# A change to a kernel

A Trainium2 kernel in Tile for eight cores. Each change is traced through the code before it is run; then its result is given, and at the end why.

## The inputs

From the reference program:

~~~python
D_MODEL = 1024
BATCH = 1
SEQ = 2048
DEPTH = 1
CTX_LEN = 256
GRID_W = 64
HEAD_SIZE = 64
N_HEADS_A = 16
WIDTH_A = N_HEADS_A * HEAD_SIZE
WIDTH_B = D_MODEL
CONV_K = 31
LORA_W = 64
LORA_A = 64
RWKV_COLS = 3 * WIDTH_A + 2 * LORA_W + 2 * LORA_A
IN_COLS = RWKV_COLS + WIDTH_A + 2 * WIDTH_B + WIDTH_B + 2 * D_MODEL
MOD_COLS = 3 * D_MODEL
NORM_EPS = 1e-6
LNX_EPS = 64e-5
LN_EPS = 1e-5
kernel_name = 'bidir_rwkv7_conformer_hybrid_dit'
_first_inputs = setup_float32
_narrow_inputs = setup_float32
~~~

The reference program's inputs, by name, type and shape, before any split over the cores:

~~~text
x: bfloat16 [1, 2048, 1024]
c: bfloat16 [1, 1024]
ctx: bfloat16 [1, 256, 1024]
c_ctx: bfloat16 [1024]
norm_w: bfloat16 [1, 1024]
w_mod: bfloat16 [1, 1024, 3072]
b_mod: bfloat16 [1, 3072]
w_in: bfloat16 [1, 1024, 9472]
mu_shift: bfloat16 [1, 3328]
w0: bfloat16 [1, 2, 1024]
w2: bfloat16 [1, 2, 64, 1024]
a0: bfloat16 [1, 2, 1024]
a2: bfloat16 [1, 2, 64, 1024]
k_k: bfloat16 [1, 1024]
k_a: bfloat16 [1, 1024]
r_k: bfloat16 [1, 16, 64]
lnx_w: bfloat16 [1, 1024]
lnx_b: bfloat16 [1, 1024]
conv_w: bfloat16 [1, 31, 1024]
conv_b: bfloat16 [1, 1024]
cln_w: bfloat16 [1, 1024]
cln_b: bfloat16 [1, 1024]
w_proj_a: bfloat16 [1, 1024, 1024]
w_proj_b: bfloat16 [1, 1024, 1024]
w_out: bfloat16 [1, 1024, 1024]
final_norm_w: bfloat16 [1024]
~~~

## The kernel

This version passes the check below. Parts that the changes do not touch are left out, as marked.

~~~python
from contextlib import ExitStack
import concourse.bass as bass
from concourse import mybir
dt = mybir.dt
AF = mybir.ActivationFunctionType
ALU = mybir.AluOpType
B16, F32, I32 = dt.bfloat16, dt.float32, dt.int32
SH = ("core_a", "core_b", "hbm")
EC = 0.6065306597126334
GROUPS = [list(range(8))]
RW = 3072
GA, U0, G0, GB, MA, MB = 3328, 4352, 5376, 6400, 7424, 8448
def input_shard_spec():
    return {
        "ctx": (None, SH, None),
        "w_mod": (None, None, SH), "b_mod": (None, SH),
        "w0": (None, None, SH), "a0": (None, None, SH),
        "w2": (None, None, None, SH), "a2": (None, None, None, SH),
        "k_k": (None, SH), "k_a": (None, SH), "r_k": (None, SH, None),
        "lnx_w": (None, SH), "lnx_b": (None, SH),
        "conv_w": (None, None, SH), "conv_b": (None, SH),
    }
def kernel(tc, ins, outs):
    nc = tc.nc
    V, S, P, PE, SP = nc.vector, nc.scalar, nc.gpsimd, nc.tensor, nc.sync
    pid = nc.partition_id()
    HS = [slice(0, 64), slice(64, 128)]
    es = ExitStack()
    with es:
        per = es.enter_context(tc.sbuf_pool(name="per", bufs=1))
        mm = es.enter_context(tc.psum_pool(name="mm", bufs=2))
        sc = es.enter_context(tc.psum_pool(name="sc", bufs=4))
        chp = es.enter_context(tc.psum_pool(name="chp", bufs=2))
        def psm(shape=(128, 512), d=F32):
            return mm.tile(list(shape), d, name="psm", tag="mm")
        def pss(shape=(128, 512), d=F32):
            return sc.tile(list(shape), d, name="pss", tag="sc")
        def newton(pool, x, shape, tag):
            y = pool.tile(shape, F32, name="nwy", tag=tag + "y")
            t = pool.tile(shape, F32, name="nwt", tag=tag + "t")
            V.tensor_scalar(out=y[:].bitcast(I32), in0=x.bitcast(I32), scalar1=-0.5, scalar2=1597463007.0, op0=ALU.mult, op1=ALU.add)
            for _ in range(3):
                V.tensor_tensor(out=t[:], in0=y[:], in1=y[:], op=ALU.mult)
                V.scalar_tensor_tensor(out=t[:], in0=t[:], scalar=-0.5, in1=x, op0=ALU.mult, op1=ALU.mult)
                V.scalar_tensor_tensor(out=y[:], in0=t[:], scalar=1.5, in1=y[:], op0=ALU.add, op1=ALU.mult)
            return y
        RS = tc.sbuf_pool(name="rs", bufs=1, side="right")
        rs_ = RS.__enter__()
        A = tc.sbuf_pool(name="pa", bufs=1)
        pa = A.__enter__()
        wm = pa.tile([128, 8, 384], B16, name="wm")
        SP.dma_start(out=wm[:], in_=ins["w_mod"][0].rearrange("(k p) c -> p k c", p=128))
        vr = pa.tile([84, 128], B16, name="vr")
        row = lambda ap: ap.rearrange("(r c) -> r c", c=128)
        S.dma_start(out=vr[68:76, :], in_=row(ins["c"][0]))
        S.dma_start(out=vr[76:84, :], in_=row(ins["c_ctx"][:]))
        S.dma_start(out=vr[0:8, :], in_=row(ins["norm_w"][0]))
        xo = per.tile([128, 2, 1024], B16, name="xo")
        SP.dma_start(out=xo[:, 0, :], in_=ins["x"][0, bass.ds(pid * 128, 128), :])
        SP.dma_start(out=xo[:, 1, :], in_=ins["x"][0, bass.ds(pid * 128 + 1024, 128), :])
        co = pa.tile([32, 1024], B16, name="co")
        S.dma_start(out=co[:], in_=ins["ctx"][0])
        wlow = pa.tile([128, 8, 256], B16, name="wlow")
        SP.dma_start(out=wlow[:], in_=ins["w_in"][0, :, RW:RW + 256].rearrange("(k p) c -> p k c", p=128))
        S.dma_start(out=vr[8:16, :], in_=row(ins["cln_w"][0]))
        S.dma_start(out=vr[16:24, :], in_=row(ins["cln_b"][0]))
        S.dma_start(out=vr[24:26, :], in_=ins["a0"][0])
# ... lines 68 to 74 left out
        bmt = pa.tile([128, 384], B16, name="bmt")
        V.memset(bmt[:], 0.0)
        P.dma_start(out=bmt[0:1, :], in_=ins["b_mod"][:, :])
        w2p = per.tile([128, 2, 128], B16, name="w2p")
        a2p = per.tile([128, 2, 128], B16, name="a2p")
        w0t = per.tile([128, 256], B16, name="w0t")
# ... lines 81 to 83 left out
        for d in range(2):
            P.dma_start(out=w2p[HS[d], d, :], in_=ins["w2"][0, d])
            P.dma_start(out=a2p[HS[d], d, :], in_=ins["a2"][0, d])
        P.dma_start(out=w0t[0:1, :], in_=ins["w0"][0].rearrange("d c -> (d c)").unsqueeze(0))
        wh = pa.tile([128, 6, 8, 128], B16, name="wh")
        for j, off in enumerate((0, 1024, 2048, G0, U0, GA)):
            SP.dma_start(out=wh[:, j], in_=ins["w_in"][0, :, bass.ds(pid * 128 + off, 128)].rearrange("(k p) c -> p k c", p=128))
        ident = per.tile([128, 128], B16, name="ident")
        P.memset(ident[:], 0.0)
        P.affine_select(out=ident[:], in_=ident[:], compare_op=ALU.not_equal, fill=1.0, base=0, pattern=[[-1, 128]], channel_multiplier=1)
        one = pa.tile([128, 128], B16, name="one")
        V.memset(one[:], 1.0)
        tri = {}
        for nm, step, op in (("Us", 1, ALU.is_gt), ("Ui", 1, ALU.is_ge), ("Ls", -1, ALU.is_gt), ("Li", -1, ALU.is_ge)):
            t = pa.tile([128, 128], B16, name="tri" + nm)
            P.affine_select(out=t[:], in_=one[:], compare_op=op, fill=0.0, base=0, pattern=[[step, 128]], channel_multiplier=-step)
            tri[nm] = t
        mA = [per.tile([128, 128], B16, name=f"mA{d}") for d in range(2)]
        mN = [per.tile([128, 64], B16, name=f"mN{d}") for d in range(2)]
        TI = [per.tile([128, 128], B16, name=f"TI{d}") for d in range(2)]
        TS = [per.tile([128, 128], B16, name=f"TS{d}") for d in range(2)]
        I1 = per.tile([128, 64], B16, name="I1")
        I2 = per.tile([128, 64], F32, name="I2")
        J1 = per.tile([128, 128], B16, name="J1")
        J2 = per.tile([128, 2], B16, name="J2")
        CM = per.tile([128, 128], B16, name="CM")
        for t in TI + TS + [J1, J2]:
            V.memset(t[:], 0.0)
        for h in range(2):
            hs = HS[h]
            for d, (a, r, n) in enumerate((("Us", "Ui", "Ls"), ("Ls", "Ls", "Us"))):
                V.tensor_copy(out=mA[d][hs, 0:64], in_=tri[a][hs, hs])
                V.tensor_copy(out=mA[d][hs, 64:128], in_=tri[r][hs, hs])
                V.tensor_copy(out=mN[d][hs, :], in_=tri[n][hs, hs])
            for d, (i, s) in enumerate((("Ui", "Us"), ("Li", "Ls"))):
                V.tensor_copy(out=TI[d][hs, hs], in_=tri[i][hs, hs])
                V.tensor_copy(out=TS[d][hs, hs], in_=tri[s][hs, hs])
            V.tensor_copy(out=I1[hs, :], in_=ident[hs, hs])
            V.tensor_scalar(out=I2[hs, :], in0=ident[hs, hs], scalar1=2.0, scalar2=None, op0=ALU.mult)
            V.memset(J1[hs, hs], 1.0)
            V.memset(J2[hs, h:h + 1], 1.0)
        V.scalar_tensor_tensor(out=CM[:], in0=J1[:], scalar=-1.0 / 64, in1=ident[:], op0=ALU.mult, op1=ALU.add)
        ON = per.tile([128, 128], B16, name="ON")
        V.memset(ON[:], 1.0 / 1024)
        orow = per.tile([128, 128], B16, name="orow")
        V.memset(orow[:], 0.0)
        V.memset(orow[0:1, :], 1.0)
        vps = pss([128, 84], B16)
        PE.transpose(vps[:], vr[:], ident[0:84, 0:84])
        vec = per.tile([128, 84], F32, name="vec")
        V.tensor_copy(out=vec[:], in_=vps[:])
        nw, clw, clb = vec[:, 0:8], vec[:, 8:16], vec[:, 16:24]
        mu = vec[:, 32:37]
        omu = per.tile([128, 5], F32, name="omu")
        V.tensor_scalar(out=omu[:], in0=mu, scalar1=-1.0, scalar2=1.0, op0=ALU.mult, op1=ALU.add)
        dv = per.tile([128, 8], F32, name="dv")
        V.tensor_scalar(out=dv[:, 0:2], in0=vec[:, 24:26], scalar1=0.5, scalar2=None, op0=ALU.mult)
        V.tensor_scalar(out=dv[:, 2:3], in0=vec[:, 27:28], scalar1=0.5, scalar2=None, op0=ALU.mult)
        V.tensor_scalar(out=dv[:, 3:4], in0=vec[:, 27:28], scalar1=-0.5, scalar2=1.0, op0=ALU.mult, op1=ALU.add)
        V.tensor_scalar(out=dv[:, 4:5], in0=vec[:, 26:27], scalar1=-1.0, scalar2=None, op0=ALU.mult)
        V.tensor_scalar(out=dv[:, 5:6], in0=vec[:, 29:30], scalar1=0.5, scalar2=None, op0=ALU.mult)
        cw = per.tile([128, 31], F32, name="cw")
        V.tensor_scalar(out=cw[:], in0=vec[:, 37:68], scalar1=0.5, scalar2=None, op0=ALU.mult)
        Jrk = per.tile([128, 128], B16, name="Jrk")
        V.tensor_scalar(out=Jrk[:], in0=J1[:], scalar1=vec[:, 28:29], scalar2=None, op0=ALU.mult)
        cth = pa.tile([128, 16], F32, name="cth")
        S.activation(out=cth[:], in_=vec[:, 68:84], func=AF.Tanh, scale=0.5)
        csil = pa.tile([128, 8, 2], B16, name="csil")
        csf = pa.tile([128, 16], F32, name="csf")
        V.scalar_tensor_tensor(out=csf[:], in0=cth[:], scalar=1.0, in1=vec[:, 68:84], op0=ALU.add, op1=ALU.mult)
        V.tensor_scalar(out=csil[:].rearrange("p k w -> p w k"), in0=csf[:].rearrange("p (w k) -> p w k", w=2), scalar1=0.5, scalar2=None, op0=ALU.mult)
        mps = psm([128, 6])
        for j in range(3):
            for k in range(8):
                PE.matmul(mps[:, 2 * j:2 * j + 2], lhsT=wm[:, k, 128 * j:128 * j + 128], rhs=csil[:, k, :], start=(k == 0), stop=False)
            PE.matmul(mps[:, 2 * j:2 * j + 2], lhsT=bmt[:, 128 * j:128 * j + 128], rhs=one[:, 0:2], start=False, stop=True)
        modl = pa.tile([128, 6], F32, name="modl")
        V.tensor_copy(out=modl[:], in_=mps[:])
        moda = per.tile([128, 8, 6], F32, name="moda")
# ... lines 163 to 167 left out
        msc = per.tile([128, 2, 8], F32, name="msc")
        for w in range(2):
            V.scalar_tensor_tensor(out=msc[:, w, :], in0=mod[:, 8:16, w], scalar=1.0, in1=nw, op0=ALU.add, op1=ALU.mult)
        ssq = pa.tile([128, 3], F32, name="ssq")
        V.memset(ssq[:], 1024.0)
        junk = pa.tile([128, 1024], B16, name="junk")
        srcs = (xo[:, 0, :], xo[:, 1, :], co[:])
        for i, src in enumerate(srcs):
            n = 32 if i == 2 else 128
            S.activation(out=junk[0:n, :], in_=src, func=AF.Square, accum_out=ssq[0:n, i:i + 1])
        V.tensor_scalar(out=ssq[:], in0=ssq[:], scalar1=1.0 / 1024, scalar2=1e-6, op0=ALU.mult, op1=ALU.add)
        rstd = newton(pa, ssq[:], [128, 3], "n0")
        pay = per.tile([128, 10, 2, 128], B16, name="pay")
        payc = pa.tile([128, 10, 32], B16, name="payc")
        for i in (2, 0, 1):
            n = 32 if i == 2 else 128
            xs = pa.tile([128, 1024], B16, name=f"xs{i}")
            V.tensor_scalar(out=xs[0:n, :], in0=srcs[i], scalar1=rstd[0:n, i:i + 1], scalar2=None, op0=ALU.mult)
            tp = pss([128, 8, 128], B16)
            for k in range(8):
                PE.transpose(tp[:, k, 0:n], xs[0:n, 128 * k:128 * k + 128], ident[0:n, 0:n])
            xt = pa.tile([128, 8, 128], B16, name=f"xt{i}")
# ... lines 190 to 199 left out
        hc = pa.tile([128, 10, 8, 32], B16, name="hc")
        hx = [pa.tile([128, 10, 8, 128], B16, name=f"hx{b}") for b in range(2)]
# ... lines 202 to 214 left out
        XPN, XSN = 34 * 66 + 260, 32 * 66 + 256
        XPs = [pa.tile([128, XPN], B16, name=f"XP{i}") for i in range(2)]
        for t in XPs:
            P.memset(t[:], 0.0)
        def project(j, evac):
            pc = psm([128, 256])
            for k in range(8):
                PE.matmul(pc[:], lhsT=wh[:, j, k, :], rhs=hc[:, k].rearrange("p r t -> p (r t)"), start=(k == 0), stop=(k == 7))
            evac(-1, pc)
            project_x(j, evac)
        def project_x(j, evac):
            for g in range(4):
                px = psm()
                rhs = hx[g // 2][:, :, 4 * (g % 2):4 * (g % 2) + 4, :]
                for k in range(8):
                    PE.matmul(px[:], lhsT=wh[:, j, k, :], rhs=rhs[:, k].rearrange("p r t -> p (r t)"), start=(k == 0), stop=(k == 7))
                evac(g, px)
        def shift_mix(XP, j, out):
            XS = pa.tile([128, XSN], B16, name="XS", tag="XS", bufs=2)
# ... lines 234 to 249 left out
        lw0 = pa.tile([128, 2304], B16, name="lw0")
        tw = rs_.tile([128, 2304], B16, name="tw")
        lw1 = rs_.tile([128, 2304], B16, name="lw1")
        rt = per.tile([128, 2304], B16, name="rt")
        kt_ = rs_.tile([128, 2304], B16, name="kt_")
        vt_ = per.tile([128, 2304], B16, name="vt_")
        c0 = 34 * 66 + 2
        def fill(XP):
            def evac(g, ps):
                if g < 0:
                    S.copy(out=XP[:, c0:c0 + 256], in_=ps[:])
                else:
                    o = XP[:, 66 * (1 + 8 * g):66 * (9 + 8 * g)].rearrange("p (r c) -> p r c", c=66)[:, :, 0:64]
                    S.copy(out=o, in_=ps[:].rearrange("p (r c) -> p r c", c=64))
            return evac
        for j, out in ((0, lw0), (1, lw1)):
            XP = XPs[j]
# ... lines 267 to 270 left out
            shift_mix(XP, 3 + j, out)
        S.activation(out=tw[:], in_=lw0[:], func=AF.Tanh)
        for n, (j, out) in enumerate(((1, kt_), (0, rt), (2, vt_))):
            project(j, fill(XPs[n % 2]))
            shift_mix(XPs[n % 2], j, out)
        ksq = pa.tile([128, 2304], B16, name="ksq")
        nkk = rs_.tile([128, 2304], B16, name="nkk")
        S.activation(out=ksq[:], in_=kt_[:], func=AF.Square, scale=vec[:, 26:27])
        kss = pss([128, 36])
        for tb in range(18):
            PE.matmul(kss[:, 2 * tb:2 * tb + 2], lhsT=ksq[:, 128 * tb:128 * tb + 128], rhs=J2[:], start=True, stop=True)
        ksf = pa.tile([128, 36], F32, name="ksf")
        V.tensor_scalar(out=ksf[:], in0=kss[:], scalar1=1e-24, scalar2=None, op0=ALU.max)
        kinv = newton(pa, ksf[:], [128, 36], "n1")
        kib = pa.tile([128, 36, 64], B16, name="kib")
        V.tensor_copy(out=kib[:], in_=kinv[:].unsqueeze(2).to_broadcast([128, 36, 64]))
        V.tensor_scalar(out=nkk[:], in0=kt_[:], scalar1=dv[:, 4:5], scalar2=None, op0=ALU.mult)
        for g in range(5):
            t0, nb = (0, 2) if g == 0 else (256 + 512 * (g - 1), 4)
            bp = pss([128, 128 * nb])
            for i in range(nb):
                tb = t0 // 128 + i
                PE.matmul(bp[:, 128 * i:128 * i + 128], lhsT=kib[:, 2 * tb:2 * tb + 2, :].rearrange("p a b -> p (a b)"), rhs=ident[:], start=True, stop=True)
            V.tensor_tensor(out=nkk[:, t0:t0 + 128 * nb], in0=nkk[:, t0:t0 + 128 * nb], in1=bp[:], op=ALU.mult)
        sga = per.tile([128, 2048], B16, name="sga")
        tg = pa.tile([128, 2048], B16, name="tg")
        zp = per.tile([128, 2048 + 32], B16, name="zp")
        P.memset(zp[:], 0.0)
        def ev_g(g, ps):
            S.activation(out=tg[:, 512 * g:512 * g + 512], in_=ps[:], func=AF.Tanh, scale=0.5)
        def ev_u(g, ps):
            V.scalar_tensor_tensor(out=zp[:, 15 + 512 * g:15 + 512 * g + 512], in0=tg[:, 512 * g:512 * g + 512], scalar=1.0, in1=ps[:], op0=ALU.add, op1=ALU.mult)
        def ev_ga(g, ps):
            t = pa.tile([128, 512], B16, name="tga", tag="tga", bufs=2)
            S.activation(out=t[:], in_=ps[:], func=AF.Tanh, scale=0.5)
            V.scalar_tensor_tensor(out=sga[:, 512 * g:512 * g + 512], in0=t[:], scalar=1.0, in1=ps[:], op0=ALU.add, op1=ALU.mult)
        project_x(3, ev_g)
        project_x(4, ev_u)
        project_x(5, ev_ga)
        A.__exit__(None, None, None)
        pb = es.enter_context(tc.sbuf_pool(name="pb", bufs=1, reuse_waits="tile"))
        RB = tc.sbuf_pool(name="rb", bufs=1, side="right", reuse_waits="tile")
        rb_ = RB.__enter__()
        R_ = tc.sbuf_pool(name="tr", bufs=2, side="right")
        tr = R_.__enter__()
        Mt = rb_.tile([128, 2, 36, 64], B16, name="Mt")
        Zs = rb_.tile([128, 2, 36, 64], B16, name="Zs")
        Qs = pb.tile([128, 2, 32, 64], B16, name="Qs")
        Sa = pb.tile([128, 2, 36, 64], B16, name="Sa")
        Y0 = pb.tile([128, 32, 64], B16, name="Y0")
        vt = pb.tile([128, 36, 64], B16, name="vt")
        Gt = pb.tile([128, 2, 36], F32, name="Gt")
        bv = pb.tile([128, 2048], B16, name="bv")
        proc = [list(range(36)), [3, 2, 1, 0] + list(range(35, 3, -1))]
        slot = [{c: i for i, c in enumerate(proc[d])} for d in range(2)]
        def batch(d, c0_, nch):
            t0, n, x = 64 * c0_, 64 * nch, c0_ >= 4
            sl = slice(t0, t0 + n)
            T = lambda nm, shape, dd=B16: tr.tile(shape, dd, name=nm, tag=nm)
            bc = lambda ap, m=nch: ap.unsqueeze(1).to_broadcast([128, m, ap.shape[1]])
            zt = pss([128, n])
            for i in range(n // 128):
                o = zt[:, 128 * i:128 * i + 128]
                PE.matmul(o, lhsT=tw[:, t0 + 128 * i:t0 + 128 * i + 128], rhs=w2p[:, d, :], start=True, stop=False)
                PE.matmul(o, lhsT=orow[:], rhs=w0t[:, 128 * d:128 * d + 128], start=False, stop=True)
            th = T("th", [128, n], F32)
            S.activation(out=th[:], in_=zt[:], func=AF.Tanh, scale=0.5)
            sg = T("sg", [128, n])
            V.tensor_scalar(out=sg[:], in0=th[:], scalar1=0.5, scalar2=0.5, op0=ALU.mult, op1=ALU.add)
            pi, px = pss([128, n]), pss([128, n])
            for i in range(n // 128):
                bl = slice(128 * i, 128 * i + 128)
                PE.matmul(pi[:, bl], lhsT=sg[:, bl], rhs=TI[d][:], start=True, stop=True)
                PE.matmul(px[:, bl], lhsT=sg[:, bl], rhs=TS[d][:], start=True, stop=True)
            einv, eex = T("einv", [128, n]), T("eex", [128, n])
            S.activation(out=einv[:], in_=pi[:], func=AF.Exp, scale=EC)
            S.activation(out=eex[:], in_=px[:], func=AF.Exp, scale=-EC)
            er = eex
            if d == 0 and x:
                er = T("er", [128, n])
                S.activation(out=er[:], in_=pi[:], func=AF.Exp, scale=-EC)
            last = 63 if d == 0 else 0
            S.activation(out=Gt[:, d, c0_:c0_ + nch], in_=pi[:].rearrange("p (c t) -> p c t", t=64)[:, :, last], func=AF.Exp, scale=-EC)
            ap_ = pss([128, n])
            PE.matmul(ap_[:], lhsT=a2p[:, d, :], rhs=lw1[:, sl], start=True, stop=True)
            ta = T("ta", [128, n])
            S.activation(out=ta[:], in_=ap_[:], func=AF.Tanh, scale=0.5, bias=dv[:, d:d + 1])
            q, an = T("q", [128, n]), T("an", [128, n])
            V.tensor_scalar(out=q[:], in0=ta[:], scalar1=dv[:, 2:3], scalar2=dv[:, 3:4], op0=ALU.mult, op1=ALU.add)
            V.tensor_scalar(out=an[:], in0=ta[:], scalar1=-0.5, scalar2=-0.5, op0=ALU.mult, op1=ALU.add)
            kd, b = T("kd", [128, n]), T("b", [128, n])
            P.tensor_tensor(out=kd[:], in0=kt_[:, sl], in1=q[:], op=ALU.mult)
            P.tensor_tensor(out=b[:], in0=nkk[:, sl], in1=an[:], op=ALU.mult)
            kx, bx = T("kx", [128, n]), T("bx", [128, n])
            V.tensor_tensor(out=kx[:], in0=kd[:], in1=einv[:], op=ALU.mult)
            V.tensor_tensor(out=bx[:], in0=b[:], in1=einv[:], op=ALU.mult)
            AR = T("AR", [128, nch, 2, 64])
            v3 = lambda ap: ap.rearrange("p (c t) -> p c t", t=64)
            V.tensor_tensor(out=AR[:, :, 0, :], in0=v3(nkk[:, sl]), in1=v3(eex[:]), op=ALU.mult)
            if x:
                V.tensor_tensor(out=AR[:, :, 1, :], in0=v3(rt[:, sl]), in1=v3(er[:]), op=ALU.mult)
            if (d == 0 and c0_ < 20) or (d == 1 and c0_ >= 20):
                vp = pss([128, nch, 64], B16)
                for c in range(nch):
                    for hs in HS:
                        PE.transpose(vp[hs, c, :], vt_[hs, t0 + 64 * c:t0 + 64 * c + 64], ident[hs, hs])
                V.tensor_copy(out=vt[:, c0_:c0_ + nch, :], in_=vp[:])
            if d == 0:
                if x:
                    rkd = T("rkd", [128, n])
                    P.tensor_tensor(out=rkd[:], in0=rt[:, sl], in1=kd[:], op=ALU.mult)
                    bp = pss([128, n])
                    PE.matmul(bp[:], lhsT=Jrk[:], rhs=rkd[:], start=True, stop=True)
                    V.tensor_tensor(out=bv[:, t0 - 256:t0 - 256 + n], in0=bp[:], in1=vt_[:, sl], op=ALU.mult)
            RWt, bk = T("RWt", [128, nch, 128]), T("bk", [128, 2, nch, 64])
            pt = pss([128, 2, nch, 64], B16)
            for c in range(nch):
                for hs in HS:
                    cs = slice(64 * c, 64 * c + 64)
                    PE.transpose(pt[hs, 0, c, :], bx[hs, cs], ident[hs, hs])
                    PE.transpose(pt[hs, 1, c, :], kx[hs, cs], ident[hs, hs])
            V.tensor_copy(out=bk[:], in_=pt[:])
            pt2 = pss([128, nch, 64], B16)
            for c in range(nch):
                for hs in HS:
                    PE.transpose(pt2[hs, c, :], AR[hs, c, 0, :], ident[hs, hs])
            V.tensor_copy(out=RWt[:, :, 64:128], in_=pt2[:])
            w = 128 if x else 64
            Ab, Ak = T("Ab", [128, nch, 128]), T("Ak", [128, nch, 128])
            for dst, src in ((Ab, bx), (Ak, kx)):
                for c4 in range(0, nch, 4):
                    pp = pss([128, 4, 128])
                    for c in range(4):
                        for hs in HS:
                            PE.matmul(pp[hs, c, 0:w], lhsT=src[hs, 64 * (c4 + c):64 * (c4 + c) + 64], rhs=AR[hs, c4 + c, 0:w // 64, :].rearrange("p a t -> p (a t)"), start=True, stop=True)
                    V.tensor_tensor(out=dst[:, c4:c4 + 4, 0:w], in0=pp[:, :, 0:w], in1=bc(mA[d][:, 0:w], 4), op=ALU.mult)
            pn = pss([128, nch, 64])
            for c in range(nch):
                for hs in HS:
                    PE.matmul(pn[hs, c, :], lhsT=AR[hs, c, 0, :], rhs=bx[hs, 64 * c:64 * c + 64], start=True, stop=True)
            Nm = T("Nm", [128, nch, 64])
            V.tensor_tensor(out=Nm[:], in0=pn[:], in1=bc(mN[d][:]), op=ALU.mult)
            Am, At, X = T("Am", [128, nch, 64]), T("At", [128, nch, 64]), T("X", [128, nch, 64])
            P.tensor_tensor(out=X[:], in0=bc(I1[:]), in1=Nm[:], op=ALU.add)
            P.tensor_tensor(out=At[:], in0=bc(I1[:]), in1=Ab[:, :, 0:64], op=ALU.subtract)
            P.tensor_tensor(out=Am[:], in0=bc(I1[:]), in1=Nm[:], op=ALU.subtract)
            for it in range(5):
                pe_ = pss([128, nch, 64])
                rhs = At if it % 2 == 0 else Am
                for c in range(nch):
                    for hs in HS:
                        PE.matmul(pe_[hs, c, :], lhsT=X[hs, c, :], rhs=rhs[hs, c, :], start=True, stop=True)
                E_ = T("E", [128, nch, 64])
                V.tensor_tensor(out=E_[:], in0=bc(I2[:]), in1=pe_[:], op=ALU.subtract)
                px2 = pss([128, nch, 64])
                for c in range(nch):
                    for hs in HS:
                        PE.matmul(px2[hs, c, :], lhsT=X[hs, c, :], rhs=E_[hs, c, :], start=True, stop=True)
                X = T("X", [128, nch, 64])
                S.copy(out=X[:], in_=px2[:])
            pv = pss([128, nch, 64])
            for c in range(nch):
                for hs in HS:
                    PE.matmul(pv[hs, c, :], lhsT=Ak[hs, c, 0:64], rhs=vt[hs, c0_ + c, :], start=True, stop=True)
            S.copy(out=RWt[:, :, 0:64], in_=pv[:])
            XT = T("XT", [128, nch, 128])
            for c4 in range(0, nch, 4):
                pp = pss([128, 4, 128])
                for c in range(4):
                    for hs in HS:
                        PE.matmul(pp[hs, c, :], lhsT=X[hs, c4 + c, :], rhs=RWt[hs, c4 + c, :], start=True, stop=True)
                S.copy(out=XT[:, c4:c4 + 4, :], in_=pp[:])
            pm = pss([128, nch, 64])
            for c in range(nch):
                for hs in HS:
                    PE.matmul(pm[hs, c, :], lhsT=XT[hs, c, 64:128], rhs=bk[hs, 0, c, :], start=True, stop=True)
            V.tensor_tensor(out=Mt[:, d, c0_:c0_ + nch, :], in0=bc(I1[:]), in1=pm[:], op=ALU.add)
            pz = pss([128, nch, 64])
            for c in range(nch):
                for hs in HS:
                    PE.matmul(pz[hs, c, :], lhsT=bk[hs, 0, c, :], rhs=XT[hs, c, 0:64], start=True, stop=False)
                    PE.matmul(pz[hs, c, :], lhsT=bk[hs, 1, c, :], rhs=vt[hs, c0_ + c, :], start=False, stop=True)
            V.tensor_tensor(out=Zs[:, d, c0_:c0_ + nch, :], in0=pz[:], in1=Gt[:, d, c0_:c0_ + nch].unsqueeze(2).to_broadcast([128, nch, 64]), op=ALU.mult)
            if x:
                pq = pss([128, nch, 64])
                for c in range(nch):
                    for hs in HS:
                        PE.matmul(pq[hs, c, :], lhsT=XT[hs, c, 64:128], rhs=Ab[hs, c, 64:128], start=True, stop=False)
                        PE.matmul(pq[hs, c, :], lhsT=ident[hs, hs], rhs=AR[hs, c, 1, :], start=False, stop=True)
                S.copy(out=Qs[:, d, c0_ - 4:c0_ - 4 + nch, :], in_=pq[:])
                py = pss([128, nch, 64])
                for c in range(nch):
                    for hs in HS:
                        PE.matmul(py[hs, c, :], lhsT=XT[hs, c, 0:64], rhs=Ab[hs, c, 64:128], start=True, stop=False)
                        PE.matmul(py[hs, c, :], lhsT=vt[hs, c0_ + c, :], rhs=Ak[hs, c, 64:128], start=False, stop=True)
                ys = Y0[:, c0_ - 4:c0_ - 4 + nch, :]
                if (d == 0) == (c0_ < 20):
                    S.copy(out=ys, in_=py[:])
                else:
                    V.tensor_tensor(out=ys, in0=ys, in1=py[:], op=ALU.add)
        def chain(d, c0_, nch):
            lo = min(slot[d][c] for c in range(c0_, c0_ + nch))
            for i in range(lo, lo + nch):
                c = proc[d][i]
                if i == 35:
                    continue
                if i == 0:
                    V.tensor_copy(out=Sa[:, d, 1, :], in_=Zs[:, d, c, :])
                    continue
                cp = chp.tile([128, 64], F32, name="cp", tag="cp")
                for hs in HS:
                    PE.matmul(cp[hs, :], lhsT=Mt[hs, d, c, :], rhs=Sa[hs, d, i, :], start=True, stop=True)
                V.scalar_tensor_tensor(out=Sa[:, d, i + 1, :], in0=cp[:], scalar=Gt[:, d, c:c + 1], in1=Zs[:, d, c, :], op0=ALU.mult, op1=ALU.add)
        for d, c0_, nch in ((0, 0, 4), (1, 0, 4), (0, 4, 8), (1, 28, 8), (0, 12, 8), (1, 20, 8), (0, 20, 8), (1, 12, 8), (0, 28, 8), (1, 4, 8)):
            batch(d, c0_, nch)
            chain(d, c0_, nch)
        R_.__exit__(None, None, None)
        zc = rb_.tile([128, 8, 2, 128], B16, name="zc")
        dg = rb_.tile([128, 31, 128], B16, name="dg")
        for i in range(31):
            P.tensor_scalar(out=dg[:, i, :], in0=ident[:], scalar1=cw[:, i:i + 1], scalar2=None, op0=ALU.mult)
        for g in range(4):
            cp = psm()
            for i in range(31):
                PE.matmul(cp[:], lhsT=dg[:, i, :], rhs=zp[:, 512 * g + i:512 * g + i + 512], start=(i == 0), stop=(i == 30))
            S.activation(out=zc[:, 4 * (g % 2):4 * (g % 2) + 4, g // 2, :], in_=cp[:].rearrange("p (s t) -> p s t", t=128), func=AF.Identity, bias=vec[:, 31:32])
        za = pb.tile([128, 8, 2, 128], B16, name="za")
        with tc.collective(replica_groups=GROUPS, shared_outs=[za[:]], sems=1) as cc:
# ... lines 499 to 501 left out
        tmb = pb.tile([128, 3, 8, 256], B16, name="tmb")
        hown = lambda k: pay[:, k].rearrange("p b t -> p (b t)")
        for wi, off in enumerate((GB, MA, MB)):
            for q in range(4):
                tw_ = rb_.tile([128, 8, 256], B16, name="tpw", tag="tpw", bufs=3)
                SP.dma_start(out=tw_[:], in_=ins["w_in"][0, :, off + 256 * q:off + 256 * q + 256].rearrange("(k p) c -> p k c", p=128))
                ps = psm([128, 2, 256])
                for m in range(2):
                    for k in range(8):
                        PE.matmul(ps[:, m, :], lhsT=tw_[:, k, 128 * m:128 * m + 128], rhs=hown(k), start=(k == 0), stop=(k == 7))
                o = tmb[:, wi, 2 * q:2 * q + 2, :]
                S.activation(out=o, in_=ps[:], func=AF.Tanh, scale=0.5)
                if wi == 0:
                    V.scalar_tensor_tensor(out=o, in0=o, scalar=1.0, in1=ps[:], op0=ALU.add, op1=ALU.mult)
# ... lines 516 to 519 left out
        zm = pb.tile([128, 256], B16, name="zm")
        S.copy(out=zm[:], in_=mp[:])
        zmb = zm[:].unsqueeze(1).to_broadcast([128, 8, 256])
        V.tensor_tensor(out=zf, in0=zf, in1=zmb, op=ALU.subtract)
        yb = pb.tile([128, 8, 256], B16, name="yb")
        S.activation(out=yb[:], in_=zf, func=AF.Square)
        vp_ = psm([128, 256])
        for k in range(8):
            PE.matmul(vp_[:], lhsT=ON[:], rhs=yb[:, k, :], start=(k == 0), stop=(k == 7))
        zv = pb.tile([128, 256], F32, name="zv")
        V.tensor_scalar(out=zv[:], in0=vp_[:], scalar1=1e-5, scalar2=None, op0=ALU.add)
        zr = newton(pb, zv[:], [128, 256], "n2")
        zrb = pb.tile([128, 256], B16, name="zrb")
        V.tensor_copy(out=zrb[:], in_=zr[:])
        V.tensor_tensor(out=zf, in0=zf, in1=zrb[:].unsqueeze(1).to_broadcast([128, 8, 256]), op=ALU.mult)
        for k in range(8):
            V.tensor_scalar(out=zf[:, k, :], in0=zf[:, k, :], scalar1=clw[:, k:k + 1], scalar2=clb[:, k:k + 1], op0=ALU.mult, op1=ALU.add)
        S.activation(out=yb[:], in_=zf, func=AF.Tanh, scale=0.5)
        V.scalar_tensor_tensor(out=yb[:], in0=yb[:], scalar=1.0, in1=zf, op0=ALU.add, op1=ALU.mult)
        V.tensor_tensor(out=yb[:], in0=yb[:], in1=tmb[:, 0], op=ALU.mult)
        RB.__exit__(None, None, None)
        RS.__exit__(None, None, None)
        wp = es.enter_context(tc.sbuf_pool(name="wp", bufs=1, side="right", reuse_waits="tile"))
        wpa, wpb, wpo = [wp.tile([128, 8, 1024], B16, name=n, tag=n) for n in ("wpa", "wpb", "wpo")]
        SP.dma_start(out=wpb[:], in_=ins["w_proj_b"][0].rearrange("(k p) c -> p k c", p=128))
        SP.dma_start(out=wpa[:], in_=ins["w_proj_a"][0].rearrange("(k p) c -> p k c", p=128))
        SP.dma_start(out=wpo[:], in_=ins["w_out"][0].rearrange("(k p) c -> p k c", p=128))
        fnw = wp.tile([128, 1024], B16, name="fnw")
        SP.dma_start(out=fnw[:], in_=ins["final_norm_w"][:].partition_broadcast(128))
        gr = wp.tile([128, 1024], F32, name="gr")
        idf = wp.tile([128, 128], F32, name="idf")
        V.tensor_scalar(out=idf[:], in0=ident[:], scalar1=0.5, scalar2=None, op0=ALU.mult)
        gc = wp.tile([128, 8], F32, name="gc")
        V.tensor_copy(out=gc[:], in_=mod[:, 16:24, 0])
        for q in range(2):
            gp = psm()
            for m in range(4):
                PE.matmul(gp[:, 128 * m:128 * m + 128], lhsT=gc[:, 4 * q + m:4 * q + m + 1].to_broadcast([128, 128]), rhs=idf[:], start=True, stop=True)
            S.copy(out=gr[:, 512 * q:512 * q + 512], in_=gp[:])
        mgb = wp.tile([128, 8, 256], B16, name="mgb")
        for q in range(4):
# ... lines 561 to 567 left out
        P1 = wp.tile([128, 2048], B16, name="P1")
        P2 = wp.tile([128, 2048], B16, name="P2")
        V.tensor_scalar(out=P2[:], in0=sga[:], scalar1=dv[:, 5:6], scalar2=None, op0=ALU.mult)
        V.tensor_scalar(out=P1[:], in0=bv[:], scalar1=vec[:, 30:31], scalar2=0.5, op0=ALU.add, op1=ALU.mult)
        V.tensor_tensor(out=P1[:], in0=P1[:], in1=sga[:], op=ALU.mult)
        for hb in (1, 0):
            ya = wp.tile([128, 8, 128], B16, name="ya", tag="ya", bufs=2)
            for gg in ((1, 0) if hb == 0 else (0, 1)):
# ... lines 576 to 583 left out
                yt = wp.tile([128, 512], B16, name="yt", tag="yt", bufs=2)
# ... lines 585 to 587 left out
                yq = wp.tile([128, 512], B16, name="yq", tag="yq", bufs=2)
                S.activation(out=yq[:], in_=pc[:], func=AF.Square)
                yc = wp.tile([128, 512], B16, name="yc", tag="yc", bufs=2)
# ... lines 591 to 594 left out
                vv = wp.tile([128, 8], F32, name="vv", tag="vv", bufs=2)
                V.tensor_scalar(out=vv[:], in0=pv[:].rearrange("p i h -> p (i h)"), scalar1=1.0 / 64, scalar2=64e-5, op0=ALU.mult, op1=ALU.add)
                rs = newton(wp, vv[:], [128, 8], "n3")
                rb = wp.tile([128, 8, 64], B16, name="rb", tag="rb", bufs=2)
# ... lines 599 to 604 left out
            yr = wp.tile([128, 8, 128], B16, name="yr", tag="yr", bufs=2)
# ... lines 606 to 609 left out
            mg = wp.tile([128, 8, 128], B16, name="mg", tag="mg", bufs=2)
            for q in range(2):
# ... lines 612 to 615 left out
                ta_ = wp.tile([128, 4, 128], B16, name="ta_", tag="ta_", bufs=2)
                V.scalar_tensor_tensor(out=ta_[:], in0=tmb[:, 1, 4 * q:4 * q + 4, 128 * hb:128 * hb + 128], scalar=1.0, in1=ps[:], op0=ALU.add, op1=ALU.mult)
                V.tensor_tensor(out=mg[:, 4 * q:4 * q + 4, :], in0=ta_[:], in1=mgb[:, 4 * q:4 * q + 4, 128 * hb:128 * hb + 128], op=ALU.add)
            oo = wp.tile([128, 1024], F32, name="oo", tag="oo", bufs=2)
# ... lines 620 to 625 left out
            jk = wp.tile([128, 1024], B16, name="jk", tag="jk")
            s1 = wp.tile([128, 1], F32, name="s1", tag="s1", bufs=2)
# ... lines 628 to 630 left out
            fin = wp.tile([128, 1024], B16, name="fin", tag="fin", bufs=2)
            V.scalar_tensor_tensor(out=fin[:], in0=oo[:], scalar=r1[:], in1=fnw[:], op0=ALU.mult, op1=ALU.mult)
            of = wp.tile([128, 8, 1024], B16, name=f"of{hb}", tag=("wpb", "of1")[hb])
# ... lines 634 to 639 left out
~~~

## The check

Each version is built for the chip and then run in the instruction-level simulator with its race detector on. The run must end, and the outputs must be finite and agree with the reference within bounds. A version can fail by a data race, a semaphore race, a deadlock, NaN or inf, wrong values, a read of memory that it has not written, or a refusal by the build. The simulator fills memory that was never written with NaN and refuses most reads of bytes that still belong to an earlier tile. Tile gives a tile its slot at its first write; tiles of one tag take their slots in the order in which the code first writes them, while other ready work may be reordered; a deadlock over slots is found when the kernel is built. The race detector takes semaphore waits and drains, with what follows from them, as order. Queue order serves between TensorE's matmuls and transposes, except in the row-tile case below; on another engine it does not order a compute instruction's write after an earlier compute instruction's read, whatever the distance. It also counts as data races, when nothing orders them, two engines on one PSUM bank and 32-partition quadrant, reads included; two matmuls from different row tiles of one tiling mode into one bank and quadrant; and two Pool instructions in which different Q7 cores both read or both write the same 16 partitions, the cores being counted from each operand's start partition. A wait on an engine's compute instruction covers its earlier compute instructions. Most reads of SBUF or PSUM bytes last written under another tensor's name are refused, padding included.

## Change 1, to the kernel above

~~~diff
--- before.py
+++ after.py
@@ -29,8 +29,8 @@
     with es:
         per = es.enter_context(tc.sbuf_pool(name="per", bufs=1))
         mm = es.enter_context(tc.psum_pool(name="mm", bufs=2))
-        sc = es.enter_context(tc.psum_pool(name="sc", bufs=4))
-        chp = es.enter_context(tc.psum_pool(name="chp", bufs=2))
+        sc = es.enter_context(tc.psum_pool(name="sc", bufs=5))
+        chp = es.enter_context(tc.psum_pool(name="chp", bufs=1))
         def psm(shape=(128, 512), d=F32):
             return mm.tile(list(shape), d, name="psm", tag="mm")
         def pss(shape=(128, 512), d=F32):
@@ -104,6 +104,7 @@
         TS = [per.tile([128, 128], B16, name=f"TS{d}") for d in range(2)]
         I1 = per.tile([128, 64], B16, name="I1")
         I2 = per.tile([128, 64], F32, name="I2")
+        NI2 = per.tile([128, 512], B16, name="NI2")
         J1 = per.tile([128, 128], B16, name="J1")
         J2 = per.tile([128, 2], B16, name="J2")
         CM = per.tile([128, 128], B16, name="CM")
@@ -120,6 +121,7 @@
                 V.tensor_copy(out=TS[d][hs, hs], in_=tri[s][hs, hs])
             V.tensor_copy(out=I1[hs, :], in_=ident[hs, hs])
             V.tensor_scalar(out=I2[hs, :], in0=ident[hs, hs], scalar1=2.0, scalar2=None, op0=ALU.mult)
+            V.tensor_scalar(out=NI2[hs, :].rearrange("p (c t) -> p c t", t=64), in0=ident[hs, hs].unsqueeze(1).to_broadcast([64, 8, 64]), scalar1=-2.0, scalar2=None, op0=ALU.mult)
             V.memset(J1[hs, hs], 1.0)
             V.memset(J2[hs, h:h + 1], 1.0)
         V.scalar_tensor_tensor(out=CM[:], in0=J1[:], scalar=-1.0 / 64, in1=ident[:], op0=ALU.mult, op1=ALU.add)
@@ -311,7 +313,7 @@
         pb = es.enter_context(tc.sbuf_pool(name="pb", bufs=1, reuse_waits="tile"))
         RB = tc.sbuf_pool(name="rb", bufs=1, side="right", reuse_waits="tile")
         rb_ = RB.__enter__()
-        R_ = tc.sbuf_pool(name="tr", bufs=2, side="right")
+        R_ = tc.sbuf_pool(name="tr", bufs=1, side="right")
         tr = R_.__enter__()
         Mt = rb_.tile([128, 2, 36, 64], B16, name="Mt")
         Zs = rb_.tile([128, 2, 36, 64], B16, name="Zs")
@@ -323,10 +325,11 @@
         bv = pb.tile([128, 2048], B16, name="bv")
         proc = [list(range(36)), [3, 2, 1, 0] + list(range(35, 3, -1))]
         slot = [{c: i for i, c in enumerate(proc[d])} for d in range(2)]
-        def batch(d, c0_, nch):
+        def batch(d, c0_, nch, lane):
             t0, n, x = 64 * c0_, 64 * nch, c0_ >= 4
             sl = slice(t0, t0 + n)
-            T = lambda nm, shape, dd=B16: tr.tile(shape, dd, name=nm, tag=nm)
+            al = dict(th="b2", RWt="b2", rkd="ta", Nm="sg", Am="einv", At="eex", X0="q", X1="an", E0="kd", E1="b")
+            T = lambda nm, shape, dd=B16: tr.tile(shape, dd, name=nm, tag=f"{al.get(nm, nm)}_{lane}")
             bc = lambda ap, m=nch: ap.unsqueeze(1).to_broadcast([128, m, ap.shape[1]])
             zt = pss([128, n])
             for i in range(n // 128):
@@ -337,6 +340,7 @@
             S.activation(out=th[:], in_=zt[:], func=AF.Tanh, scale=0.5)
             sg = T("sg", [128, n])
             V.tensor_scalar(out=sg[:], in0=th[:], scalar1=0.5, scalar2=0.5, op0=ALU.mult, op1=ALU.add)
+            yield
             pi, px = pss([128, n]), pss([128, n])
             for i in range(n // 128):
                 bl = slice(128 * i, 128 * i + 128)
@@ -351,6 +355,7 @@
                 S.activation(out=er[:], in_=pi[:], func=AF.Exp, scale=-EC)
             last = 63 if d == 0 else 0
             S.activation(out=Gt[:, d, c0_:c0_ + nch], in_=pi[:].rearrange("p (c t) -> p c t", t=64)[:, :, last], func=AF.Exp, scale=-EC)
+            yield
             ap_ = pss([128, n])
             PE.matmul(ap_[:], lhsT=a2p[:, d, :], rhs=lw1[:, sl], start=True, stop=True)
             ta = T("ta", [128, n])
@@ -361,6 +366,7 @@
             kd, b = T("kd", [128, n]), T("b", [128, n])
             P.tensor_tensor(out=kd[:], in0=kt_[:, sl], in1=q[:], op=ALU.mult)
             P.tensor_tensor(out=b[:], in0=nkk[:, sl], in1=an[:], op=ALU.mult)
+            yield
             kx, bx = T("kx", [128, n]), T("bx", [128, n])
             V.tensor_tensor(out=kx[:], in0=kd[:], in1=einv[:], op=ALU.mult)
             V.tensor_tensor(out=bx[:], in0=b[:], in1=einv[:], op=ALU.mult)
@@ -382,6 +388,7 @@
                     bp = pss([128, n])
                     PE.matmul(bp[:], lhsT=Jrk[:], rhs=rkd[:], start=True, stop=True)
                     V.tensor_tensor(out=bv[:, t0 - 256:t0 - 256 + n], in0=bp[:], in1=vt_[:, sl], op=ALU.mult)
+            yield
             RWt, bk = T("RWt", [128, nch, 128]), T("bk", [128, 2, nch, 64])
             pt = pss([128, 2, nch, 64], B16)
             for c in range(nch):
@@ -395,6 +402,7 @@
                 for hs in HS:
                     PE.transpose(pt2[hs, c, :], AR[hs, c, 0, :], ident[hs, hs])
             V.tensor_copy(out=RWt[:, :, 64:128], in_=pt2[:])
+            yield
             w = 128 if x else 64
             Ab, Ak = T("Ab", [128, nch, 128]), T("Ak", [128, nch, 128])
             for dst, src in ((Ab, bx), (Ak, kx)):
@@ -404,35 +412,50 @@
                         for hs in HS:
                             PE.matmul(pp[hs, c, 0:w], lhsT=src[hs, 64 * (c4 + c):64 * (c4 + c) + 64], rhs=AR[hs, c4 + c, 0:w // 64, :].rearrange("p a t -> p (a t)"), start=True, stop=True)
                     V.tensor_tensor(out=dst[:, c4:c4 + 4, 0:w], in0=pp[:, :, 0:w], in1=bc(mA[d][:, 0:w], 4), op=ALU.mult)
+                    yield
             pn = pss([128, nch, 64])
             for c in range(nch):
                 for hs in HS:
                     PE.matmul(pn[hs, c, :], lhsT=AR[hs, c, 0, :], rhs=bx[hs, 64 * c:64 * c + 64], start=True, stop=True)
             Nm = T("Nm", [128, nch, 64])
             V.tensor_tensor(out=Nm[:], in0=pn[:], in1=bc(mN[d][:]), op=ALU.mult)
-            Am, At, X = T("Am", [128, nch, 64]), T("At", [128, nch, 64]), T("X", [128, nch, 64])
+            Am, At, X = T("Am", [128, nch, 64]), T("At", [128, nch, 64]), T("X1", [128, nch, 64])
             P.tensor_tensor(out=X[:], in0=bc(I1[:]), in1=Nm[:], op=ALU.add)
             P.tensor_tensor(out=At[:], in0=bc(I1[:]), in1=Ab[:, :, 0:64], op=ALU.subtract)
             P.tensor_tensor(out=Am[:], in0=bc(I1[:]), in1=Nm[:], op=ALU.subtract)
+            yield
             for it in range(5):
                 pe_ = pss([128, nch, 64])
                 rhs = At if it % 2 == 0 else Am
+                fold = it % 2 == 1
+                if fold:
+                    for hs in HS:
+                        PE.matmul(pe_[hs, :, :].rearrange("p c t -> p (c t)"), lhsT=ident[hs, hs], rhs=NI2[hs, 0:n], start=True, stop=False)
                 for c in range(nch):
                     for hs in HS:
-                        PE.matmul(pe_[hs, c, :], lhsT=X[hs, c, :], rhs=rhs[hs, c, :], start=True, stop=True)
-                E_ = T("E", [128, nch, 64])
-                V.tensor_tensor(out=E_[:], in0=bc(I2[:]), in1=pe_[:], op=ALU.subtract)
+                        PE.matmul(pe_[hs, c, :], lhsT=X[hs, c, :], rhs=rhs[hs, c, :], start=not fold, stop=True)
+                E_ = T(f"E{it % 2}", [128, nch, 64])
+                if it % 2 == 0:
+                    V.tensor_tensor(out=E_[:], in0=bc(I2[:]), in1=pe_[:], op=ALU.subtract)
+                else:
+                    S.activation(out=E_[:], in_=pe_[:], func=AF.Copy, scale=-1.0)
+                yield
                 px2 = pss([128, nch, 64])
                 for c in range(nch):
                     for hs in HS:
                         PE.matmul(px2[hs, c, :], lhsT=X[hs, c, :], rhs=E_[hs, c, :], start=True, stop=True)
-                X = T("X", [128, nch, 64])
-                S.copy(out=X[:], in_=px2[:])
+                X = T(f"X{it % 2}", [128, nch, 64])
+                if it % 2 == 0:
+                    S.copy(out=X[:], in_=px2[:])
+                else:
+                    V.tensor_copy(out=X[:], in_=px2[:])
+                yield
             pv = pss([128, nch, 64])
             for c in range(nch):
                 for hs in HS:
                     PE.matmul(pv[hs, c, :], lhsT=Ak[hs, c, 0:64], rhs=vt[hs, c0_ + c, :], start=True, stop=True)
             S.copy(out=RWt[:, :, 0:64], in_=pv[:])
+            yield
             XT = T("XT", [128, nch, 128])
             for c4 in range(0, nch, 4):
                 pp = pss([128, 4, 128])
@@ -440,11 +463,13 @@
                     for hs in HS:
                         PE.matmul(pp[hs, c, :], lhsT=X[hs, c4 + c, :], rhs=RWt[hs, c4 + c, :], start=True, stop=True)
                 S.copy(out=XT[:, c4:c4 + 4, :], in_=pp[:])
+            yield
             pm = pss([128, nch, 64])
             for c in range(nch):
                 for hs in HS:
                     PE.matmul(pm[hs, c, :], lhsT=XT[hs, c, 64:128], rhs=bk[hs, 0, c, :], start=True, stop=True)
             V.tensor_tensor(out=Mt[:, d, c0_:c0_ + nch, :], in0=bc(I1[:]), in1=pm[:], op=ALU.add)
+            yield
             pz = pss([128, nch, 64])
             for c in range(nch):
                 for hs in HS:
@@ -452,12 +477,14 @@
                     PE.matmul(pz[hs, c, :], lhsT=bk[hs, 1, c, :], rhs=vt[hs, c0_ + c, :], start=False, stop=True)
             V.tensor_tensor(out=Zs[:, d, c0_:c0_ + nch, :], in0=pz[:], in1=Gt[:, d, c0_:c0_ + nch].unsqueeze(2).to_broadcast([128, nch, 64]), op=ALU.mult)
             if x:
+                yield
                 pq = pss([128, nch, 64])
                 for c in range(nch):
                     for hs in HS:
                         PE.matmul(pq[hs, c, :], lhsT=XT[hs, c, 64:128], rhs=Ab[hs, c, 64:128], start=True, stop=False)
                         PE.matmul(pq[hs, c, :], lhsT=ident[hs, hs], rhs=AR[hs, c, 1, :], start=False, stop=True)
                 S.copy(out=Qs[:, d, c0_ - 4:c0_ - 4 + nch, :], in_=pq[:])
+                yield
                 py = pss([128, nch, 64])
                 for c in range(nch):
                     for hs in HS:
@@ -468,9 +495,9 @@
                     S.copy(out=ys, in_=py[:])
                 else:
                     V.tensor_tensor(out=ys, in0=ys, in1=py[:], op=ALU.add)
-        def chain(d, c0_, nch):
+        def chain(d, c0_, nch, step):
             lo = min(slot[d][c] for c in range(c0_, c0_ + nch))
-            for i in range(lo, lo + nch):
+            for i in (lo + step,):
                 c = proc[d][i]
                 if i == 35:
                     continue
@@ -481,9 +508,25 @@
                 for hs in HS:
                     PE.matmul(cp[hs, :], lhsT=Mt[hs, d, c, :], rhs=Sa[hs, d, i, :], start=True, stop=True)
                 V.scalar_tensor_tensor(out=Sa[:, d, i + 1, :], in0=cp[:], scalar=Gt[:, d, c:c + 1], in1=Zs[:, d, c, :], op0=ALU.mult, op1=ALU.add)
-        for d, c0_, nch in ((0, 0, 4), (1, 0, 4), (0, 4, 8), (1, 28, 8), (0, 12, 8), (1, 20, 8), (0, 20, 8), (1, 12, 8), (0, 28, 8), (1, 4, 8)):
-            batch(d, c0_, nch)
-            chain(d, c0_, nch)
+        def lane_run(lane, d, c0_, nch):
+            yield from batch(d, c0_, nch, lane)
+            for i in range(nch):
+                yield
+                chain(d, c0_, nch, i)
+        todo = [(0, 0, 4), (1, 0, 4), (0, 4, 8), (1, 28, 8), (0, 12, 8), (1, 20, 8), (0, 20, 8), (1, 12, 8), (0, 28, 8), (1, 4, 8)]
+        NL, STAG = 3, 10
+        live = [None] * NL
+        tick = 0
+        while todo or any(live):
+            for l in range(NL):
+                if live[l] is None and todo and tick >= l * STAG:
+                    live[l] = lane_run(l, *todo.pop(0))
+                if live[l] is not None:
+                    try:
+                        next(live[l])
+                    except StopIteration:
+                        live[l] = None
+            tick += 1
         R_.__exit__(None, None, None)
         zc = rb_.tile([128, 8, 2, 128], B16, name="zc")
         dg = rb_.tile([128, 31, 128], B16, name="dg")
~~~

### Trace

1. The hunks, in order.
 - PSUM pools: `sc` goes from 4 to 5 buffers and `chp` from 2 to 1.
 - `NI2` is a new `per` tile, [128, 512] bf16, 1024 bytes per partition, filled once per half.
 - `tr` goes from `bufs=2` to `bufs=1`.
 - `batch` takes a `lane`, and its tags become `{alias}_{lane}` through the dictionary `al`.
 - `yield` lines cut `batch` into segments.
 - The initial X takes the name `X1`; later X and E tiles alternate `X0`/`X1` and `E0`/`E1`.
 - On odd `it`, the 2I term goes through the PE as `ident` times `NI2`, and E is evacuated by `AF.Copy, scale=-1.0`. Odd X copies move to `V`.
 - `chain` does one step per call, and a loop drives three generators with `STAG` 10.

2. PSUM banks. `mm` 2 + `sc` 5 + `chp` 1 = 8 tiles of one bank each, and the Trainium skill's PSUM page gives 8 banks. The largest `pss` shape is [128, 512] fp32, or [128, 2, 8, 64] bf16, which is 2048 bytes in both cases. The total fits exactly.

3. `NI2`: who writes it? `NI2[hs, :]` viewed as [64, 8, 64] takes `ident[hs, hs]` broadcast over 8, times -2.0. The two halves h=0 and h=1 fill all 128 partitions and 512 columns. It is written before the batches, and -2 is exact in bf16. Input and output both start in the same quadrant.

4. The fold. For `it` 1 and 3, `PE.matmul(pe_[hs, :, :]..., lhsT=ident[hs, hs], rhs=NI2[hs, 0:n], start=True, stop=False)` has K=64, M=64 and 512 columns (256 when nch=4). Does the second half's start clear the first half's bits? The PSUM page limits clearing to the written quadrants: 0-63, then 64-127. They are disjoint.
 The per-chunk matmuls then use `start=not fold`, False, on columns whose bits the fold has just set, so by those bits they add on the chip: pe_ = -2I + X·A. Negating gives 2I - X·A, the same as the old `I2 - pe_`. Even trips keep start=True and the V subtraction. A later start on a bank only clears bits; finished chunks keep their data.
 Row tile 0 writes partitions 0-63 and row tile 64 writes partitions 64-127, so no two row tiles share a quadrant.

5. The new ScalarE line reads fp32 PSUM and writes bf16 SBUF, which is legal for that engine. Copy is listed as a function, and ACTIVATE applies `scale * in + bias` first. The new V copy `X[:] <- px2[:]` has one PSUM input. Both are legal.

6. Aliased tags with one slot: does a new tile evict a live one?
 - `b2`: th is read only by sg. RWt is first written after `pt2`.
 - `ta`: q and an read ta in segment 3. rkd follows in segment 4.
 - `sg`: read by the `pi`/`px` matmuls, then Nm.
 - `einv`: read by kx and bx, then Am.
 - `eex`: for d=1, er is eex and the AR multiply reads it in segment 4. At comes after that.
 - `kd`: readers kx and rkd end in segment 4, then E0. `b`: its reader is bx, then E1.
 - `q`: its reader is the kd product, then X0. `an`: its reader is the b product, then X1.

7. The X rotation by hand. The initial X is X1. At it=0, px2 reads X1 and X0 is written. At it=1, pe_ and px2 read X0 and a new X1 is written; the old X1 was last read by it=0's px2. At it=4, X1 is read and X0 written. The `XT` matmuls read X0, and the lane's next `q` comes only after the whole batch. E0 serves it 0, 2, 4; each one's readers (that trip's px2) precede the next write. Every old holder's last access stands earlier in the program than the new first write.

8. Could slots deadlock? Each `pss` tile is allocated and evacuated between two yields, so none is held across a switch; `pi` and `px` are the most live together, 2 of 5. With step 7, each slot wait points only to earlier instructions, so program order itself satisfies every wait. `cp` with one buffer waits for the previous V read, also earlier. No cycle appears.

9. Do chain steps run before their inputs exist? Count the yields. For nch=4 without x: 5+2+1+10+3 = 21, so chain steps fall on nexts 23-26. For nch=8 with x: 5+4+1+10+3+2 = 25, and chain falls on nexts 27-34.
 Lane starts: lane 0 tick 0 (0,0); lane 1 tick 10 (1,0); lane 2 tick 20 (0,4); then lane 0 tick 26 (1,28), lane 1 tick 36 (0,12), lane 2 tick 54 (1,20), lane 0 tick 60 (0,20), lane 1 tick 70 (1,12), lane 2 tick 88 (0,28), lane 0 tick 94 (1,4).
 Chain ticks for d=0: 22-25, 46-53, 62-69, 86-93, 114-121. For d=1: 32-35, 52-59, 80-87, 96-103, 120-127. Both run in slot order: `lo` for (1,28) is 4, following slots 0-3. Each `Sa[hs, d, i]` read has its writer earlier.

10. Shared `vt` and `Y0`. `vt` 20-27 is written by (1,20) at tick 57, and (0,20) starts at 60. `vt` 12-19 is written at tick 39, and (1,12) starts at 70. The closest pair is (0,0) writing at tick 3 and (1,0) starting at 10. `Y0` copy then add: (1,20) at tick 79, (0,20) at 85; (0,12) at 61, (1,12) at 95; (1,28) at 51, (0,28) at 113; (0,4) at 45, (1,4) at 119. Copies always come first.

11. Unwritten halves for c0_=0: AR plane 1 and Ab and Ak columns 64-127 stay unwritten, but their readers are under `if x` or use `0:w` with w=64. `NI2[hs, 0:256]` matches n=256. No stale bytes are read under another name.

12. SBUF space. Old `tr`: 7×2048 + 17×1024 = 31744, times 2 = 63488. New: 6×2048 + 11×1024 = 23552, times 3 = 70656. With `NI2`, growth is 8192.
 Live in the scan: `per` about 33776 (with `NI2`), `rs` 18432, Mt and Zs 18432, the scan tiles of `pb` 30496, `tr` 70656: about 171.8 KB of about 212,800 bytes. Counting all of `pb` (55072) gives about 196.4 KB.
 If `rb` also reserved zc, dg and the `tpw` slots, 24320 more, beneath `tr`, the sum would be about 220.7 KB and too large. Those tiles are made after `R_.__exit__`, so the printed order lets them take the freed bytes; whether the allocator does so is not shown.

13. The later `wp` phase: `per` 33776 + `pb` 55072 + `wp`. `wp` is 49152 (weights), 2048+4096+512+32 (fnw, gr, idf, gc), 4096 (mgb), 8192 (P1, P2), 4096+6144+2048 (ya, yt/yq/yc, rb), 4096+4096+2048 (yr, mg, ta_), 8192+2048+4096 (oo, jk, fin) and 16384 (of1): about 121.4 KB. The total is near 210.3 KB against about 212,800 bytes, so `NI2`'s 1024 bytes fit, barring large tiles in omitted lines.

14. Weighing. Dataflow, accumulation bits, lane order and slot order all close. The riskiest new access is the accumulation onto the folded -2I, whose written bits are set by the start=True matmul covering every column in the same quadrants. The remaining doubt is space, and it hangs on how the `rb` pool is laid out. The forecast is a pass, with a build refusal for space as the main alternative.

Verdict before the run: it passes the check (chance of passing: 70 in 100).

### Result

The version was refused by the build.

~~~text
ValueError: Not enough space for pool "tr" with 69 kb per partition, max_allocated=0 in MemoryType.SB. There was 61.3125 kb per partition left
Pool allocated at kernel.py:355
~~~

## Why change 1 failed

Another version passed the same check. Against the failing version:

~~~diff
--- before.py
+++ after.py
@@ -328,7 +328,7 @@
         def batch(d, c0_, nch, lane):
             t0, n, x = 64 * c0_, 64 * nch, c0_ >= 4
             sl = slice(t0, t0 + n)
-            al = dict(th="b2", RWt="b2", rkd="ta", Nm="sg", Am="einv", At="eex", X0="q", X1="an", E0="kd", E1="b")
+            al = dict(th="b2", RWt="b2", rkd="ta", Nm="sg", Am="einv", At="eex", X0="q", X1="an", E0="kd", E1="b", XT="kb")
             T = lambda nm, shape, dd=B16: tr.tile(shape, dd, name=nm, tag=f"{al.get(nm, nm)}_{lane}")
             bc = lambda ap, m=nch: ap.unsqueeze(1).to_broadcast([128, m, ap.shape[1]])
             zt = pss([128, n])
@@ -367,7 +367,8 @@
             P.tensor_tensor(out=kd[:], in0=kt_[:, sl], in1=q[:], op=ALU.mult)
             P.tensor_tensor(out=b[:], in0=nkk[:, sl], in1=an[:], op=ALU.mult)
             yield
-            kx, bx = T("kx", [128, n]), T("bx", [128, n])
+            kbx = T("kb", [128, 2, n])
+            kx, bx = kbx[:, 0, :], kbx[:, 1, :]
             V.tensor_tensor(out=kx[:], in0=kd[:], in1=einv[:], op=ALU.mult)
             V.tensor_tensor(out=bx[:], in0=b[:], in1=einv[:], op=ALU.mult)
             AR = T("AR", [128, nch, 2, 64])
@@ -433,7 +434,7 @@
                         PE.matmul(pe_[hs, :, :].rearrange("p c t -> p (c t)"), lhsT=ident[hs, hs], rhs=NI2[hs, 0:n], start=True, stop=False)
                 for c in range(nch):
                     for hs in HS:
-                        PE.matmul(pe_[hs, c, :], lhsT=X[hs, c, :], rhs=rhs[hs, c, :], start=not fold, stop=True)
+                        PE.matmul(pe_[hs, c, :], lhsT=X[hs, c, :], rhs=rhs[hs, c, :], start=not fold, stop=not fold or c == nch - 1)
                 E_ = T(f"E{it % 2}", [128, nch, 64])
                 if it % 2 == 0:
                     V.tensor_tensor(out=E_[:], in0=bc(I2[:]), in1=pe_[:], op=ALU.subtract)
@@ -546,7 +547,7 @@
         hown = lambda k: pay[:, k].rearrange("p b t -> p (b t)")
         for wi, off in enumerate((GB, MA, MB)):
             for q in range(4):
-                tw_ = rb_.tile([128, 8, 256], B16, name="tpw", tag="tpw", bufs=3)
+                tw_ = rb_.tile([128, 8, 256], B16, name="tpw", tag="tpw", bufs=2)
                 SP.dma_start(out=tw_[:], in_=ins["w_in"][0, :, off + 256 * q:off + 256 * q + 256].rearrange("(k p) c -> p k c", p=128))
                 ps = psm([128, 2, 256])
                 for m in range(2):
~~~

The scan pool `tr` does not fit beside the other open pools. Its new tags per lane are six of 2048 bytes and eleven of 1024, or 23552 bytes. Three lanes make 70656 bytes, the message's 69 kb, against 61.3125 kb (62784 bytes) left: 7872 bytes short. The passing kernel's `tr` took 63488 bytes. The diff adds 7168 there and 1024 for `NI2`.

Little is left because `rb` sits on the same right side, is entered before `tr` and is still open. The numbers fit it being charged for all its tiles, including `zc`, `dg` and three `tpw` slots, 24320 bytes first written after `R_.__exit__`. The message gives only the sizes. The rule is worked out from them and the code's tile sizes, and the repair bears it out: an open pool's whole size counts, late tiles included.

The repair needs both parts. `XT="kb"`, with `kbx = T("kb", [128, 2, n])` holding kx and bx in one 2048-byte slot, drops one 2048-byte tag per lane: 64512 bytes (63 kb), still above 61.3125. `tpw` with `bufs=2` frees 4096 bytes in `rb`, giving 65.3125 kb. That cures the shortage. Sharing the slot is safe in program order, since kx and bx have had their last reads (the `pn` matmuls at the latest) before XT is written. The changed `stop=` takes no memory and has no part in this refusal.

On a chip. The build refuses this version, so no program exists and nothing reaches a chip.

The trace in hindsight. Step 12 went wrong, at its close. It reached 70656 bytes for `tr` and about 220.7 KB with `rb` counted whole, about 7,800 bytes over the limit and near the real 7872. It then set that aside because "Those tiles are made after `R_.__exit__`, so the printed order lets them take the freed bytes". That was assumed, not checked.

`RB` is entered before `R_` on the same side and exited only much later, and `zc`, `dg` and `tw_` are all `rb_.tile(...)`. `tr` is therefore stacked above a pool still to grow. The step gave a total with `pb` whole, tiles written only after the scan included, yet settled on counting `rb` in part. Under whole counting the passing kernel comes to about 212,500 of about 212,800 bytes, so it fits with almost nothing to spare, while this diff adds 8192. The last step left the doubt as an alternative instead of settling it.

Step 10 also has a slip that does not bear on the refusal. It calls (0,0) and (1,0) the closest pair on `vt`, 7 ticks apart, but (1,20) writes at tick 57 and (0,20) starts at 60, only 3 apart. The order it argues still holds.

To carry over. When a change enlarges a pool stacked above another open pool, add up the lower pool with every tile it ever makes, late ones included, and compare the growth with the passing kernel's spare bytes.
